# A change to a kernel

A Trainium2 kernel in raw Bass. Each change is traced through the code before it is run; then its result is given, and at the end why.

## The inputs

From the reference program:

~~~python
D_MODEL = 1024
BATCH = 1
SEQ = 512
DEPTH = 2
CHUNK = 64
N_EVEN = (DEPTH + 1) // 2
N_ODD = DEPTH // 2
D_MIX = D_MODEL
D_A = D_MIX // 2
A_HEADS = 8
A_HEAD_DIM = D_A // A_HEADS
A_CONV = 4
LRU_C = 8.0
D_B = D_MIX // 2
B_GROUPS = 8
B_GROUP_DIM = D_B // B_GROUPS
SGU_BLOCK = 128
N_HEADS = 16
HEAD_DIM = D_MODEL // N_HEADS
N_PREV_CHUNKS = 8
BAND = (N_PREV_CHUNKS + 1) * CHUNK
MAX_REL = 256
N_REL = 2 * MAX_REL + 1
D_FF = 2752
FFN_CONV = 3
EPS = 1e-6
NEG_INF = -1e30
kernel_name = "hybrid_rglru_sgu_bandattn_convffn"
~~~

The reference program's inputs, by name, type and shape:

~~~text
x: float32 [1, 512, 1024]
norm_ab: float32 [1, 1024]
w_in_ab: float32 [1, 1024, 2048]
lru_conv_w: float32 [1, 4, 512]
lru_conv_b: float32 [1, 512]
lru_gate_r_w: float32 [1, 8, 64, 64]
lru_gate_r_b: float32 [1, 512]
lru_gate_i_w: float32 [1, 8, 64, 64]
lru_gate_i_b: float32 [1, 512]
lru_lambda: float32 [1, 512]
sgu_ln_g: float32 [1, 512]
sgu_ln_b: float32 [1, 512]
sgu_w: float32 [1, 8, 128, 128]
sgu_b: float32 [1, 8, 128]
w_out_ab: float32 [1, 1024, 1024]
norm_attn: float32 [1, 1024]
w_qkv: float32 [1, 1024, 3072]
rel_bias: float32 [1, 16, 513]
w_o: float32 [1, 1024, 1024]
norm_ffn: float32 [2, 1024]
ffn_w_up: float32 [2, 1024, 5504]
ffn_conv_w: float32 [2, 3, 5504]
ffn_conv_b: float32 [2, 5504]
ffn_w_down: float32 [2, 2752, 1024]
norm_final: float32 [1024]
~~~

## The kernel

This version passes the check below. Parts that the changes do not touch are left out, as marked.

~~~python
from contextlib import ExitStack
import numpy as np
import concourse.bass as bass
from concourse import mybir
F32 = mybir.dt.float32
F32R = mybir.dt.float32r
ACT = mybir.ActivationFunctionType
ALU = mybir.AluOpType
P = 128
D = 1024
T = 512
KT = D // P
CHUNK = 64
HEADS, HD = 16, 64
PAIRS = HEADS // 2
# ... lines 16 to 26 left out
RAW = 6
RING = 3
UNIT = KT * P
# ... lines 30 to 43 left out
U_V = U_QKV
U_QK0 = U_V + 4
U_PAIR = U_QK0 + 2
U_LATE = U_PAIR + 3 * PAIRS - 3
U_WO = U_QKV + 3 * PAIRS
# ... lines 49 to 53 left out
TURNS = UNITS // RAW - 3
# ... lines 55 to 71 left out
ROOT_BANKS = [2, 5]
AG_BANKS = [3, 5, 0, 1]
SGU_BANKS = [4, 6, 7]
# ... lines 75 to 82 stand in the diff
CONV_BANKS = [3, 4]
# ... lines 84 to 89 stand in the diff
LATE_SQUARE_BANK = 6
LATE_SPLITS = {1: 2, 4: 3}
LATE_SCORE_BANKS = [[2, 0], [4, 5], [6, 7]]
# ... lines 93 to 99 stand in the diff
TURN_BANK = 4
# ... lines 101 to 107 stand in the diff
SCORE_GROUPS = [[(3, 0)], [(2, 0), (0, 384)], [(1, 0)]]
SCORE_STEPS = [(hh, i) for hh in range(2) for group in SCORE_GROUPS for i, _ in group]
P_OFF = [0, 128, 384, 768]
P_COLS = 1280
TR_GROUPS = [[(hh, i, j) for i, j in blocks] for hh in range(2)
# ... lines 113 to 115 left out
TR_EACH = len(TR_GROUPS)
# ... lines 117 to 119 left out
FIRST_UNROLLED, LAST_UNROLLED = 15 * RAW, 22 * RAW
# ... lines 121 to 130 left out
def trunk(nc, x_in, weights, params, rel_rev, ln_g, ln_b, sgu_b, gain_row, out):
    ctx = ExitStack()
    with ctx:
# ... lines 134 to 148 left out
        raw = persistent("raw", [P, RAW, UNIT], F32)
# ... lines 150 to 161 left out
        psums = small[:, 10:18]
# ... lines 163 to 211 left out
        with ExitStack() as phase:
            def att_mem(name, shape, dt):
                return phase.enter_context(nc.sbuf_tensor(name, shape, dt))
            vo = att_mem("vo", [P, PAIRS, 2, T], F32R)
# ... lines 216 to 225 left out
            p_sb = att_mem("p_sb", [P, 2, P_COLS], F32)
# ... lines 227 to 233 left out
        bank = [ctx.enter_context(nc.psum_tensor(f"bank{i}", [P, T], F32)) for i in range(8)]
# ... lines 235 to 237 left out
        raw_in = [sem(f"raw_in{i}") for i in range(RAW)]
# ... lines 239 to 266 left out
        v_mm, v_hi_done, v_lo_done, vw_mm, vw_out, wo_mm = (
            sem(n) for n in ("v_mm", "v_hi_done", "v_lo_done", "vw_mm", "vw_out", "wo_mm"))
        qkv_out, qk_hi, qk_lo, score_mm, score_out, exp_done, p_norm = (
            sem(n) for n in ("qkv_out", "qk_hi", "qk_lo", "score_mm", "score_out", "exp_done", "p_norm"))
        ptr_mm, ptr_hi, ptr_lo, av_mm, o_half, o_sum, o_hi, o_lo, rsum_inv = (
            sem(n) for n in ("ptr_mm", "ptr_hi", "ptr_lo", "av_mm", "o_half", "o_sum", "o_hi", "o_lo", "rsum_inv"))
# ... lines 273 to 278 left out
            return par[:, bass.ds(m + (C_GAIN + norm * KT), 1)] if not isinstance(m, int) \
                else par[:, C_GAIN + norm * KT + m:C_GAIN + norm * KT + m + 1]
        def lru_par(m, k):
# ... lines 282 to 307 stand in the diff
            return (TR_BANKS if c < PAIRS - 1 else LATE_TR_BANKS)[t]
        def vw_count(c, n):
            return 4 * c + [0, 2, 1, 3][n] + 1 if c < EARLY else 4 * EARLY + 2 * (c - EARLY) + n + 1
# ... lines 311 to 315 left out
        def transposed(buf, t):
            if t == TR_EACH - 1:
                return buf[:, :, 1024:1280]
            return buf[:, t // 2, 512 * (t % 2):512 * (t % 2) + 512]
        def transposed_bank(c, t):
            src = bank[tr_bank(c, t)][:]
            return src.rearrange("p (h n) -> p h n", h=2) if t == TR_EACH - 1 else src
# ... lines 323 to 332 left out
        def _(sp):
            def load_unit(c, turn=0):
                n = c + RAW * turn
                if c >= RAW or not isinstance(turn, int):
                    sp.wait_ge(w_lo, n - (RAW - 1))
                at = weights[n] if isinstance(n, int) else weights[bass.ds(n, 1)].rearrange("u p c -> (u p) c")
                sp.dma_start(raw[:, c % RAW, :], at).then_inc(raw_in[c % RAW], 16)
# ... lines 340 to 349 left out
            for c in range(U_BV[0], RAW):
                load_unit(c)
# ... lines 352 to 358 left out
            for c in range(RAW, 2 * RAW + 3):
                load_unit(c)
            sp.wait_ge(ext_done, 1)
            sp.dma_start(ext_d, ext[:]).then_inc(ext_out, 16)
            load_unit(2 * RAW + 3)
            sp.wait_ge(ext_out, 16)
            sp.dma_start(bias_d, bass.AP(ext_d.tensor, P - 1, [[EXT, HEADS], [-1, P], [1, T]])).then_inc(bias_out, 16)
            for c in range(2 * RAW + 4, 3 * RAW):
                load_unit(c)
# ... lines 368 to 374 left out
            def load_turned(c, hh):
                sp.wait_ge(p_stored[hh], 16 * c + 16)
                sp.wait_ge(av_mm, 2 * c)
                for b in range(4):
                    sp.dma_start(pt[32 * b:32 * b + 32, hh].rearrange("p (a n) -> p a n", a=4),
                                 bass.AP(p_d.tensor, hh * P * P_COLS + b * QUARTER,
                                         [[P_COLS, 32], [32 * P_COLS, 4], [1, QUARTER]])).then_inc(p_in[hh], 16)
            with sp.Fori(0, FIRST_UNROLLED // RAW - 3) as turn:
                for c in range(3 * RAW, 4 * RAW):
# ... lines 384 to 398 stand in the diff
                for c in range(3 * RAW, 4 * RAW):
                    load_unit(c, turn)
            sp.wait_ge(w_used, U_DOWN[1])
            sp.dma_start(gain_rows, bass.AP(gain_row.tensor, D // 2, [[0, P], [1, D // 2]])).then_inc(gain_in, 16)
            sp.wait_ge(blocks_done, MT_ROW)
            for c in range(RAW * (TURNS + 2), UNITS):
                load_unit(c)
                n = c - RAW * (TURNS + 2)
# ... lines 407 to 424 left out
        def _(pool):
# ... lines 426 to 430 left out
            def split_lo(c, turn=0):
                pool.wait_ge(w_hi, c + 1 + RAW * turn)
                low, high = (w[:, c % RING].rearrange("p k c -> p (k c)") for w in (wl, wh))
                nc.gpsimd.tensor_tensor(low[:, 0:FIRST], raw[:, c % RAW, 0:FIRST], high[:, 0:FIRST], ALU.subtract
                                        ).then_inc(w_half, 1)
                nc.gpsimd.tensor_tensor(low[:, FIRST:], raw[:, c % RAW, FIRST:], high[:, FIRST:],
                                        ALU.subtract).then_inc(w_lo, 1)
# ... lines 438 to 464 left out
            for c in range(4, 7):
                split_lo(c)
            conv_lo(0)
            conv_lo(1)
            split_lo(7)
            conv_lo(2)
            conv_lo(3)
            for c in range(8, 13):
                split_lo(c)
            v_split_lo(0)
            split_lo(13)
            v_split_lo(1)
            pool.wait_ge(raw_in[U_SGU % RAW], 16 * (U_SGU // RAW + 1))
            pool.wait_ge(w_lo, 14)
            pool.wait_ge(v_lo, 2)
            nc.gpsimd.memset(raw[CHUNK:P, U_SGU % RAW].rearrange("p (g i) -> p g i", g=GROUPS)[:, :, 0:CHUNK],
                             0.0).then_inc(sgu_masked, 1)
            pool.wait_ge(sgu_masked, 1)
            split_lo(14)
            split_lo(U_SGU)
            split_lo(16)
            y_split_lo(0)
            y_split_lo(1)
            split_lo(17)
            y_split_lo(2)
            y_split_lo(3)
            split_lo(18)
            y_split_lo(4)
            y_split_lo(5)
            split_lo(19)
            y_split_lo(6)
            y_split_lo(7)
            split_lo(20)
            assert U_OUT == 3 * RAW
            for c in range(U_OUT + 3, 4 * RAW):
                split_lo(c)
            with pool.Fori(1, FIRST_UNROLLED // RAW - 3) as turn:
                for c in range(3 * RAW, 4 * RAW):
                    split_lo(c, turn)
# ... lines 504 to 508 left out
            def q_split_lo(c):
                pool.wait_ge(qk_hi, 2 * c + 1)
                nc.gpsimd.tensor_tensor(ql[:], q_sb[:], qh[:], ALU.subtract).then_inc(ql_pool, 1)
# ... lines 512 to 525 stand in the diff
                    split_lo(c, turn)
            for c in range(RAW * (TURNS + 3), UNITS):
                split_lo(c)
        @block.scalar
        def _(act):
            def split_hi(c, turn=0):
                if c >= UNITS:
                    return
                act.wait_ge(raw_in[c % RAW], 16 * (c // RAW + 1) + 16 * turn)
                if c == U_SGU:
                    act.wait_ge(sgu_masked, 1)
                if c >= RING:
                    act.wait_ge(w_used, c - (RING - 1) + RAW * turn)
                nc.scalar.activation(wh[:, c % RING].rearrange("p k c -> p (k c)"), raw[:, c % RAW],
                                     ACT.Copy).then_inc(w_hi, 1)
# ... lines 541 to 556 left out
            def statistics(norm, table=None, unit=None):
# ... lines 558 to 562 left out
                if unit is not None:
                    split_hi(unit)
                act.wait_ge(spread_mm, 1)
                nc.scalar.activation(rstd[:], bank[STAT_BANK][:], ACT.Copy).then_inc(rstd_done, 1)
            def wide_statistics(norm, unit=None):
                act.wait_ge(x_acc, norm * KT + KT)
                nc.scalar.activation(acch, acc[:], ACT.Copy).then_inc(wide_hi, 1)
                if unit is not None:
                    split_hi(unit)
# ... lines 572 to 603 left out
            split_hi(4)
# ... lines 605 to 614 left out
            split_hi(6)
# ... lines 616 to 619 left out
            split_hi(7)
# ... lines 621 to 642 left out
            split_hi(8)
# ... lines 644 to 652 left out
            split_hi(9)
            for m in range(MT_A):
                nc.scalar.activation(decay[:, m], rec[:, m], ACT.Exp, scale=lru_rate[:, m:m + 1]).then_inc(decay_done, 1)
            split_hi(10)
# ... lines 657 to 664 left out
            split_hi(11)
# ... lines 666 to 674 left out
            split_hi(12)
# ... lines 676 to 692 left out
            split_hi(13)
# ... lines 694 to 698 left out
            split_hi(14)
            gelu_up(2)
            split_hi(U_SGU)
            gelu_up(3)
            gelu_gate(0)
            split_hi(16)
            split_y(0)
            gelu_gate(1)
            split_hi(17)
            for s in range(1, 5):
                split_y(s)
            split_hi(18)
            split_y(5)
            gelu_gate(2)
            split_hi(19)
# ... lines 714 to 716 left out
            split_hi(20)
            def residual_tiles(first_unit, stage):
                for m in range(KT):
                    split_hi(first_unit + m + 3)
# ... lines 721 to 723 left out
            def ffn(layer):
                base = U_UP[layer]
                def gate_up(j, turn):
                    split_hi(base + 2 * j + 3 + layer, turn)
                    if layer == 0:
                        split_hi(base + 2 * j + 4, turn)
                    act.wait_ge(conv_done[layer], 2 * j + 1 + RAW * turn)
                    nc.scalar.activation(cg[:], bank[CONV_BANKS[0]][:], ACT.Silu).then_inc(silu_done[layer], 1)
                    if layer:
                        split_hi(base + 2 * j + 5, turn)
# ... lines 734 to 740 left out
                if layer == 0:
                    split_hi(base + 2 * FF_PAIRS + 3)
# ... lines 743 to 748 left out
                def down(mm, turn):
                    for u in range(3):
                        split_hi(base + 3 * mm + u + 3, turn)
# ... lines 752 to 756 left out
                if layer == 0:
                    wide_statistics(stage + 1, U_V + 3)
                    preload(ACT.Exp)
                    split_hi(U_QK0)
# ... lines 761 to 763 left out
            def load_bias(c):
                if c >= 2:
                    act.wait_ge(score_out, 8 * (c - 1))
# ... lines 767 to 777 left out
            def split_second_v(n):
                act.wait_ge(vw_out, vw_count(EARLY - 1, n))
                nc.scalar.activation(v_part(1, n, 0), by_head(v_sum[:, n]), ACT.Copy).then_inc(v_hi_done, 1)
            def split_qk(c, which):
                act.wait_ge(qkv_out, 2 * c + which + 1)
                nc.scalar.activation((kh if which else qh)[:], (k_sb if which else q_sb)[:],
                                     ACT.Copy).then_inc(qk_hi, 1)
            def exponentials(c):
                for n, (hh, i) in enumerate(SCORE_STEPS):
                    act.wait_ge(score_out, 8 * c + n + 1)
                    blk = p_sb[:, hh, P_OFF[i]:P_OFF[i] + P * (i + 1)]
                    nc.scalar.activation(blk, blk, ACT.Exp, scale=-1.0, bias=neg_min[:, 4 * hh + i:4 * hh + i + 1],
                                         accum_out=psums[:, 4 * hh + i:4 * hh + i + 1]).then_inc(exp_done, 1)
            def split_transposed(c, t):
# ... lines 792 to 795 left out
            def half_o(c, hh):
                act.wait_ge(av_mm, 2 * c + hh + 1)
                half, other = slice(HD * hh, HD * hh + HD), slice(HD * (1 - hh), HD * (1 - hh) + HD)
                if hh == 0 and c >= 1:
                    act.wait_ge(o_lo, c)
                nc.scalar.activation(o_sb[half], bank[av_bank(c, hh)][other, :], ACT.Copy).then_inc(o_half, 1)
            def split_o(c):
                act.wait_ge(o_sum, 2 * c + 2)
                nc.scalar.activation(oh[:, c], o_sb[:], ACT.Copy).then_inc(o_hi, 1)
            def normalise(c, hh):
                act.wait_ge(rsum_inv, 2 * c + hh + 1)
                for h, i in SCORE_STEPS:
                    if h == hh:
                        blk = p_sb[:, hh, P_OFF[i]:P_OFF[i] + P * (i + 1)]
                        nc.scalar.activation(blk, blk, ACT.Copy, scale=psums[:, 4 * hh + i:4 * hh + i + 1]
                                             ).then_inc(p_norm, 1)
            def p_split_hi(c, hh):
                act.wait_ge(p_in[hh], 64 * c + 64)
                if c:
                    act.wait_ge(av_mm, 2 * c)
                for n in range(2):
# ... lines 817 to 849 stand in the diff
                split_o(c - 1)
                split_hi(unit)
                for t in range(TR_EACH):
                    split_transposed(c, t)
                split_hi(unit + 1)
                half_o(c, 0)
# ... lines 856 to 861 stand in the diff
                split_first_v(n)
            split_hi(U_PAIR)
            split_qk(0, 0)
            split_hi(U_PAIR + 1)
            split_qk(0, 1)
            split_hi(U_PAIR + 2)
            for c in range(PAIRS - 1):
                attend(c)
            attend_last(PAIRS - 1)
            for m in range(KT):
# ... lines 872 to 875 left out
                if m in LATE_SPLITS:
                    split_hi(U_UP[1] - 1 + LATE_SPLITS[m])
            wide_statistics(3, U_UP[1] + 3)
            ffn(1)
            for c in range(U_ROWS + 3, UNITS):
                split_hi(c)
# ... lines 882 to 900 left out
        def _(dve):
# ... lines 902 to 908 left out
            ts = nc.vector.tensor_scalar
# ... lines 910 to 928 left out
            def statistics(norm):
# ... lines 930 to 934 left out
                link(ts(stat, var, 1.0 / D, None, ALU.mult))
# ... lines 936 to 956 left out
            def decay_rate():
                rate = bank[LAM_BANK][:, 0:4]
                dve.wait_ge(lam_series, 1)
                link(ts(rate, lru_rate, 0.0, None, ALU.max))
                link(stt(rate, num, 2.0, rate, ALU.mult, ALU.add))
                ts(lru_rate, rate, -8.0, None, ALU.mult).then_inc(rate_done, 1)
                ts(lru_rate2, rate, -16.0, None, ALU.mult).then_inc(rate_done, 1)
# ... lines 964 to 968 left out
            link(ts(lru_rate, lam, -1.0, None, ALU.mult))
            tt(ln_var, lam, lru_rate, ALU.max).then_inc(lam_abs, 1)
            dve.wait_ge(lam_exp, 1)
            link(ts(den, num, 2.0, None, ALU.add))
# ... lines 973 to 975 left out
            link(ts(series, ratio2, 1.0 / 17, None, ALU.mult))
# ... lines 977 to 1023 left out
            link(ts(ext[:, 0:EXT_CLIP], relt[:, 0:1].to_broadcast([HEADS, EXT_CLIP]), -1.0, None, ALU.mult))
            ts(ext[:, EXT_CLIP:EXT], relt[:, 0:EXT - EXT_CLIP], -1.0, None, ALU.mult).then_inc(ext_done, 1)
# ... lines 1026 to 1029 left out
            ts(ln_var, ln_mv[:, :, 1], EPS, None, ALU.add).then_inc(ln_var_done, 1)
# ... lines 1031 to 1041 left out
            link(ts(ln_tmp, ln_tmp, -0.5, 1.5, ALU.mult, ALU.add))
# ... lines 1043 to 1108 left out
            def residual_tiles(first_unit, stage):
                for m in range(KT):
                    dve.wait_ge(w_used, first_unit + m + 1)
# ... lines 1112 to 1114 left out
            def ffn(layer):
# ... lines 1116 to 1118 left out
                def conv(t, turn, u, c, at):
                    dve.wait_ge(w_used, base + t + 1 + RAW * turn)
                    tt(u[:, 2:], bank[UP_BANKS[t % 6]][:], rstd[:], ALU.mult).then_inc(up_free[layer], 1)
                    dve.wait_ge(up_free[layer], t + 1 + RAW * turn)
                    tap = [par[:, bass.ds(at + k, 1)] if not isinstance(at, int) else par[:, at + k:at + k + 1]
                           for k in range(4)]
                    link(ts(c[:], u[:, 2:2 + T], tap[2], tap[3], ALU.mult, ALU.add))
# ... lines 1126 to 1157 left out
                def down(mm, turn):
                    m = mm + 2 * turn
                    dve.wait_ge(w_used, base_d + 3 * mm + 3 + RAW * turn)
# ... lines 1161 to 1172 left out
            def qk_evacuate(c, which):
                dve.wait_ge(w_used, (unit_k if which else unit_q)(c) + 1)
                if c >= 1:
                    if which == 0 and c > 1:
                        dve.wait_ge(ql_pool, c - 1)
                    else:
                        dve.wait_ge(qk_lo, c + which)
                ps = bank[proj_bank(c, which)]
                if which == 0:
                    stt(q_sb[:], ps[:], -(HD ** -0.5), rstd[:], ALU.mult, ALU.mult).then_inc(qkv_out, 1)
                else:
                    tt(k_sb[:], ps[:], rstd[:], ALU.mult).then_inc(qkv_out, 1)
            def qk_split_lo(c, which):
                dve.wait_ge(qk_hi, 2 * c + which + 1)
                hi, lo = (kh, kl) if which else (qh, ql)
                tt(lo[:], (k_sb if which else q_sb)[:], hi[:], ALU.subtract).then_inc(qk_lo, 1)
# ... lines 1189 to 1192 left out
            def second_v_lo(n):
                dve.wait_ge(v_hi_done, 4 + n + 1)
                tt(v_part(1, n, 1), by_head(v_sum[:, n]), v_part(1, n, 0), ALU.subtract).then_inc(v_lo_done, 1)
            def vw_evacuate(c, n):
                if n < (3 if c < EARLY else 1):
                    dve.wait_ge(vw_mm, 3 * c + n + 1 if c < EARLY else 3 * EARLY + c - EARLY + 1)
                else:
                    dve.wait_ge(w_used, unit_vw(c) + 1)
                ps = bank[vw_bank(c, n)][:]
                if c >= EARLY:
                    m = 2 * (c - EARLY) + n
                    ins = tt(x[:, m], x[:, m], ps, ALU.add)
                elif c == 0:
                    ins = ts(v_sum[:, n], ps, rstd_col[:, n:n + 1], None, ALU.mult)
                else:
                    dve.wait_ge(vw_out, vw_count(c - 1, n))
                    ins = stt(v_sum[:, n], ps, rstd_col[:, n:n + 1], v_sum[:, n], ALU.mult, ALU.add)
                ins.then_inc(vw_out, 1)
            def scores(c, g, hh):
                if g == 0 and hh == 0:
                    dve.wait_ge(bias_in[c % 2], 16 * (c // 2 + 1))
                    if c:
                        dve.wait_ge(p_stored[1], 16 * c)
                dve.wait_ge(score_mm, 6 * c + 2 * g + hh + 1)
                nc.vector.memset(gate_word[:, 3 * hh + g:3 * hh + g + 1], 0.0)
                for i, col in SCORE_GROUPS[g]:
                    n = P * (i + 1)
                    nc.vector.tensor_tensor_reduce(
                        out=p_sb[:, hh, P_OFF[i]:P_OFF[i] + n],
                        in0=bank[score_bank(c, g, hh)][:, col:col + n], in1=bias[:, c % 2, hh, T - n:T],
                        scale=1.0, scalar=3.0e38, op0=ALU.add, op1=ALU.min,
                        accum_out=neg_min[:, 4 * hh + i:4 * hh + i + 1]).then_inc(score_out, 1)
            def inverse_sums(c, hh):
                dve.wait_ge(exp_done, 8 * c + 4 * hh + 4)
                r = psums[:, 4 * hh:4 * hh + 4]
                nc.vector.reciprocal(r, r).then_inc(rsum_inv, 1)
            def normalise(c, hh):
                inverse_sums(c, hh)
                dve.wait_ge(rsum_inv, 2 * c + hh + 1)
                for h, i in SCORE_STEPS:
                    if h == hh:
                        blk = p_sb[:, hh, P_OFF[i]:P_OFF[i] + P * (i + 1)]
                        ts(blk, blk, psums[:, 4 * hh + i:4 * hh + i + 1], None, ALU.mult).then_inc(p_norm, 1)
            def turn_p(c, hh):
                dve.wait_ge(p_norm, 8 * c + 4 * hh + 4)
                if c:
                    dve.wait_ge(p_stored[hh], 16 * c)
                if hh:
                    dve.wait_ge(p_turned, 10 * (2 * c + hh))
                for i in range(4):
                    for j in range(i + 1):
                        at = 32 * (TURNED_AT[j] + i - j)
                        blk = p_sb[:, hh, P_OFF[i] + P * j:P_OFF[i] + P * j + P].rearrange("p (b c) -> p b c", b=4)
                        nc.vector.transpose(p_blocks[hh][:, :, at:at + 32], blk).then_inc(p_turned, 1)
            def transposed_split_lo(c, t):
                dve.wait_ge(ptr_hi, t + 1)
                tt(transposed(ptl, t), transposed_bank(c, t), transposed(pth, t), ALU.subtract).then_inc(ptr_lo, 1)
            def o_add(c, hh):
                dve.wait_ge(o_half, 2 * c + hh + 1)
                half = slice(HD * hh, HD * hh + HD)
                tt(o_sb[half], bank[av_bank(c, hh)][half, :], o_sb[half], ALU.add).then_inc(o_sum, 1)
            def o_split_lo(c):
                dve.wait_ge(o_hi, c + 1)
                tt(ol[:, c], o_sb[:], oh[:, c], ALU.subtract).then_inc(o_lo, 1)
            def all_scores(c):
                for hh in range(2):
                    for g in range(3):
                        scores(c, g, hh)
            def attend(c):
                all_scores(c)
                qk_evacuate(c + 1, 0)
                inverse_sums(c, 0)
# ... lines 1265 to 1272 stand in the diff
                    vw_evacuate(c, 2)
# ... lines 1274 to 1308 stand in the diff
            for n in range(4):
                first_v_lo(n)
            for which in range(2):
                qk_evacuate(0, which)
                qk_split_lo(0, which)
            for c in range(PAIRS - 1):
                attend(c)
            attend_last(PAIRS - 1)
            def late_add(m):
                if m in LATE_ENDS:
                    dve.wait_ge(w_used, U_LATE + 1 + LATE_ENDS[m])
# ... lines 1320 to 1338 left out
            ts(part_eps, row_sums, 1.0 / D, EPS, ALU.mult, ALU.add).then_inc(part_done, 1)
            dve.wait_ge(part_done, 1)
            link(ts(part_half, part_eps, -0.5, None, ALU.mult))
# ... lines 1342 to 1379 left out
        def _(pe):
# ... lines 1381 to 1384 left out
            def tiles(dst, unit, ks, first, last, src=(None, None)):
                mh, ml = src
                slot = unit % RING
                for n, k in enumerate(ks):
# ... lines 1389 to 1391 left out
            def whole(unit, b, turn=0, src=None):
                pe.wait_ge(w_lo, unit + 1 + RAW * turn)
                tiles(bank[b][:], unit, range(KT), True, True, src or (xh, xl)).then_inc(w_used, 1)
            def first_units(unit, banks, norm):
                a, b = bank[banks[0]][:], bank[banks[1]][:]
# ... lines 1397 to 1492 left out
            def gate_items(items):
                slot = U_GATES % RING
                for item in items:
# ... lines 1496 to 1500 left out
                    elif g:
# ... lines 1502 to 1530 left out
            def mix_items(items):
                slot = U_SGU % RING
                for item in items:
# ... lines 1534 to 1538 left out
                    elif item < 3:
# ... lines 1540 to 1560 left out
            def residual_start(unit, banks, src, order, ready):
                for b in range(OUT_AHEAD):
                    pe.wait_ge(w_lo, unit + b + 1)
                    for n, k in enumerate(order[:-1]):
                        if b == 0:
                            ready(n)
                        tiles(bank[banks[b]][:], unit + b, [k], n == 0, False, src)
                ready(KT - 1)
                for b in range(OUT_AHEAD):
                    tiles(bank[banks[b]][:], unit + b, [order[-1]], False, True, src).then_inc(w_used, 1)
# ... lines 1571 to 1579 left out
            def ffn(layer):
# ... lines 1581 to 1597 left out
                def k_tile(dst, m, kt, cols, turn=0):
                    u, k = divmod(kt, KT)
                    slot = (base + 3 * m + u) % RING
                    if k == 0:
                        pe.wait_ge(w_lo, base + 3 * m + u + 1 + RAW * turn)
# ... lines 1603 to 1692 left out
            def project(c, which, ks=range(KT)):
                unit = (unit_k if which else unit_q)(c)
                if ks[0] == 0:
                    pe.wait_ge(w_lo, unit + 1)
                    if which == 0 and c == 1:
# ... lines 1698 to 1704 stand in the diff
                    ins.then_inc(w_used, 1)
# ... lines 1706 to 1712 stand in the diff
                slot = unit % RING
                pe.wait_ge(w_lo, unit + 1)
                for n in range(4):
                    vw_free(c, n)
# ... lines 1717 to 1729 left out
            def early_output(c, n):
                unit = unit_vw(c)
                if n == 0:
                    pe.wait_ge(w_lo, unit + 1)
                    pe.wait_ge(o_lo, EARLY)
                output_half(bank[vw_bank(c, n)][:], unit, n, 0, range(EARLY), True, True
                            ).then_inc(w_used if n else vw_mm, 1)
            def late_output(m, ks):
                for k in ks:
                    n = LATE_STEPS.index((m, k))
                    unit, at = U_LATE + 1 + n // KT, n % KT
                    if at == 0:
                        pe.wait_ge(w_half, unit + 1)
                    if at == FIRST // P:
                        pe.wait_ge(w_lo, unit + 1)
                    ins = product(bank[RES_BANKS[2][m]][:], wh[:, unit % RING, at], wl[:, unit % RING, at],
                                  oh[:, EARLY + k], ol[:, EARLY + k], k == 0, k == EARLY - 1)
                    if at == KT - 1:
                        ins.then_inc(w_used, 1)
                    elif k == EARLY - 1:
                        ins.then_inc(wo_mm, 1)
            def scores(c):
                pe.wait_ge(qk_lo, c + 2)
                if c == 0:
                    pe.wait_ge(v_lo_done, 4)
                for g in range(3):
                    if g < 2 and c >= 2:
# ... lines 1757 to 1763 stand in the diff
                            for hh in range(2):
                                rows = slice(HD * hh, HD * hh + HD)
                                ins = nc.tensor.matmul(bank[score_bank(c, g, hh)][:, col:col + keys],
                                                       q[rows, P * i:P * i + P], k[rows, 0:keys],
                                                       start=start, stop=stop)
                                if stop and n == len(SCORE_GROUPS[g]) - 1:
                                    ins.then_inc(score_mm, 1)
# ... lines 1771 to 1776 stand in the diff
                        ins = nc.tensor.transpose(bank[tr_bank(c, t)][:, P * n:P * n + P],
                                                  p_sb[:, hh, P_OFF[i] + P * j:P_OFF[i] + P * j + P], ident[:])
                    ins.then_inc(ptr_mm, 1)
            def weighted_v(c):
# ... lines 1781 to 1787 stand in the diff
                        for p in (pth, ptl):
                            at = slice(TURNED_AT[j], TURNED_AT[j] + 4 - j)
                            turned_p = p[:, hh].rearrange("p (a n t) -> p a n t", a=4, t=32)[:, :, at]
                            ins = nc.tensor.matmul(dst[:, :, j:4], v, turned_p, start=j == 0 and p is pth,
                                                   stop=j == 3 and p is ptl)
                    ins.then_inc(av_mm, 1)
# ... lines 1794 to 1801 stand in the diff
                        nc.tensor.matmul(bank[av_bank(c, hh)][:, P * j:T], v, pth[:, hh, at], start=j == 0, stop=False)
                        ins = nc.tensor.matmul(bank[av_bank(c, hh)][:, P * j:T], v, ptl[:, hh, at],
# ... lines 1804 to 1807 left out
            project(0, 0)
            project(0, 1)
            project(1, 0, range(Q_AHEAD))
            for c in range(PAIRS - 1):
                scores(c)
# ... lines 1813 to 1855 stand in the diff
            for m in range(6):
                late_output(m, range(LATE_READY, EARLY))
            late_output(6, range(EARLY))
            pe.wait_ge(x_ready, 2 * KT + 2)
            late_output(7, range(EARLY))
# ... lines 1861 to 1864 left out
def pack_weights(w_in, gate_r, gate_i, sgu_w, w_out, w_qkv, w_o, w_up, w_down):
# ... lines 1866 to 1868 left out
    for g, w in enumerate((gate_r, gate_i)):
# ... lines 1870 to 1875 left out
    parts = [a_x, b_v[0:2], gates, b_v[2:], b_u, a_g[0:2], sgu, a_g[2:], column_tiles(w_out)]
# ... lines 1877 to 1885 left out
    parts += up(w_up[0]) + [down(w_down[0])]
    w_q, w_k = (column_tiles(w_qkv[:, D * n:D * n + D]) for n in range(2))
# ... lines 1888 to 1890 left out
    o_late = np.stack([o_tiles[m, :, EARLY + k] for m, k in LATE_STEPS], 1)
    o_late = o_late.reshape(P, 4, UNIT).transpose(1, 0, 2)
# ... lines 1893 to 1901 stand in the diff
    return np.concatenate([p.reshape(-1, P, UNIT) for p in parts], 0)
def pack_params(norms, conv_w, conv_b, lru_conv_w, lru_conv_b, r_b, i_b, lam):
# ... lines 1904 to 1942 left out
~~~

## The check

Each version is built for the chip and then run in the instruction-level simulator with its race detector on. The run must end, and the outputs must be finite and agree with the reference within bounds. A version can fail by a data race, a semaphore race, a deadlock, NaN or inf, wrong values, a read of memory that it has not written, or a refusal by the build. The simulator fills memory that was never written with NaN and refuses most reads of bytes that still belong to an earlier tile.

## Change 1, to the kernel above

~~~diff
--- before.py
+++ after.py
@@ -75,8 +75,8 @@
 OUT_AHEAD = 2
 WO_AHEAD = 5
 LATE_READY = PAIRS // 2 - 1
-LATE_STEPS = [(0, 0), (0, 1), (1, 0), (1, 1), (0, 2), (1, 2)]
-LATE_STEPS += [(m, k) for m in range(2, 6) for k in range(PAIRS // 2 - 1)] + [(m, PAIRS // 2 - 1) for m in range(6)]
+LATE_ORDER = [2, 3, 0, 1, 4, 5]
+LATE_STEPS = [(m, k) for m in LATE_ORDER for k in range(PAIRS // 2 - 1)] + [(m, PAIRS // 2 - 1) for m in range(6)]
 LATE_STEPS += [(m, k) for m in range(6, 8) for k in range(PAIRS // 2)]
 LATE_ENDS = {LATE_STEPS[n][0]: n // KT + 1 for n in range(KT - 1, 4 * KT, KT) if LATE_STEPS[n][1] == PAIRS // 2 - 1}
 UP_BANKS = [0, 1, 2, 5, 6, 7]
@@ -84,6 +84,7 @@
 ATT_PROJ_BANKS = [0, 1]
 SCORE_BANKS = [[2, 3], [4, 5], [6, 7]]
 Q_AHEAD = 5
+AV_AFTER_K = (4, 5)
 EARLY = PAIRS // 2
 V_BANKS = [0, 2, 5, 6]
 LATE_AV_BANKS = [6, 3]
@@ -93,7 +94,6 @@
 LATE_TR_BANKS = [2, 0, 4, 5, 6]
 FIRST_QK_BANKS = [1, 3]
 SPARE_BANKS = [7, 6, 3]
-EARLY_BANKS = [3, 7]
 ROW_BANKS = [0, 1, 2, 5]
 PART_BANK = 6
 SCALE_BANK = 3
@@ -101,7 +101,10 @@
 TT = T // P
 ROW_SPLIT = 16
 AV_BANKS = [2, 4]
-LAST_AV_BANKS = [7, 3]
+EARLY_AV_BANKS = [6, 5]
+LAST_AV_BANKS = [7, 5]
+EARLY_BANKS = [2, 4]
+LAST_EARLY_BANKS = [1, 3, 1, 7]
 RES_BANKS = [[6, 2] + [3, 4] * 3, [3, 4] * 4, [1, 7, 2, 0, 4, 5, 3, 7], [3, 4] * 4]
 Y_ORDER = [0, 1, 4, 5, 6, 7, 2, 3]
 SGU_FILL = [range(0, 3), range(3, 6), range(6, KT)]
@@ -282,26 +285,27 @@
             return par[:, C_LRU + 8 * m + k:C_LRU + 8 * m + k + 1]
         def tile_of(buf, m):
             return buf[:, m] if isinstance(m, int) else buf[:, bass.ds(m, 1), :]
+        def first_unit(c):
+            return U_PAIR + 3 * c - (c > EARLY)
         def unit_q(c):
-            return U_PAIR + 3 * (c - 1) if c else U_QK0
+            return first_unit(c - 1) if c else U_QK0
         def unit_k(c):
-            if c == EARLY + 1:
-                return U_PAIR + 3 * EARLY + 1
-            return U_PAIR + 3 * (c - 1) + 2 if c else U_QK0 + 1
+            return first_unit(c - 1) + 2 - (c == EARLY + 1) if c else U_QK0 + 1
         def unit_vw(c):
-            if c == EARLY:
-                return U_PAIR + 3 * EARLY + 2
-            return U_PAIR + 3 * c + 1 if c < PAIRS - 1 else U_LATE
+            if c >= PAIRS - 2:
+                return first_unit(PAIRS - 1) + c - PAIRS + 2
+            return first_unit(c + (c >= EARLY)) + 1
         def proj_bank(c, which):
             if c == 0:
                 return FIRST_QK_BANKS[which]
-            return ATT_PROJ_BANKS[(c - 1) % 2]
+            return ATT_PROJ_BANKS[which if c == EARLY + 1 else (c - 1) % 2]
         def vw_bank(c, n):
-            if c == PAIRS - 1:
-                return [1, 3][n]
-            return [ATT_PROJ_BANKS[(c + 1) % 2] if c < EARLY else SPARE_BANKS[2], *SPARE_BANKS][n]
+            if c >= EARLY:
+                return EARLY_BANKS[n] if c < PAIRS - 2 else LAST_EARLY_BANKS[2 * (c - PAIRS + 2) + n]
+            return [ATT_PROJ_BANKS[(c + 1) % 2], *SPARE_BANKS][n]
         def av_bank(c, hh):
-            return (AV_BANKS if c < PAIRS - 2 else LAST_AV_BANKS if c == PAIRS - 2 else LATE_AV_BANKS)[hh]
+            banks = AV_BANKS if c < EARLY else EARLY_AV_BANKS if c < PAIRS - 2 else LAST_AV_BANKS
+            return (banks if c < PAIRS - 1 else LATE_AV_BANKS)[hh]
         def score_bank(c, g, hh):
             return (SCORE_BANKS if c < PAIRS - 1 else LATE_SCORE_BANKS)[g][hh]
         def tr_bank(c, t):
@@ -384,15 +388,13 @@
                     load_unit(c, turn)
             n = FIRST_UNROLLED
             for c in range(PAIRS - 1):
-                while n < U_PAIR + 3 * c + 9:
+                while n < first_unit(c + 1) + RAW:
                     load_unit(n)
                     n += 1
                 store_blocks(c, 0)
                 store_blocks(c, 1)
-                for hh in range(2):
-                    load_unit(n + hh)
-                    load_turned(c, hh)
-                n += 2
+                load_turned(c, 0)
+                load_turned(c, 1)
             for c in range(n, LAST_UNROLLED):
                 load_unit(c)
             with sp.Fori(LAST_UNROLLED // RAW - 3, TURNS - 1) as turn:
@@ -512,14 +514,15 @@
             for c in range(FIRST_UNROLLED, U_PAIR + 3):
                 split_lo(c)
             for c in range(PAIRS - 1):
-                unit = U_PAIR + 3 * (c + 1)
+                unit = first_unit(c + 1)
                 q_split_lo(c + 1)
                 split_lo(unit)
                 split_lo(unit + 1)
                 p_split_lo(c, 0)
-                split_lo(unit + 2)
+                if c != EARLY - 1:
+                    split_lo(unit + 2)
                 p_split_lo(c, 1)
-            for c in range(U_PAIR + 3 * PAIRS, LAST_UNROLLED):
+            for c in range(first_unit(PAIRS), LAST_UNROLLED):
                 split_lo(c)
             with pool.Fori(LAST_UNROLLED // RAW - 3, TURNS) as turn:
                 for c in range(3 * RAW, 4 * RAW):
@@ -817,33 +820,32 @@
                     at = slice(2 * QUARTER * n, 2 * QUARTER * n + 2 * QUARTER)
                     nc.scalar.activation(pth[:, hh, at], pt[:, hh, at], ACT.Copy).then_inc(p_hi, 1)
             def attend(c):
-                unit = U_PAIR + 3 * (c + 1)
+                unit = first_unit(c + 1)
                 load_bias(c + 1)
                 exponentials(c)
                 normalise(c, 0)
                 normalise(c, 1)
                 split_qk(c + 1, 0)
                 split_hi(unit)
-                if c == EARLY:
+                if c in AV_AFTER_K:
                     split_qk(c + 1, 1)
                 if c:
                     half_o(c - 1, 0)
                     half_o(c - 1, 1)
-                if c == EARLY:
+                split_hi(unit + 1)
+                if c:
                     split_o(c - 1)
-                split_hi(unit + 1)
-                if c and c != EARLY:
-                    split_o(c - 1)
+                if c not in AV_AFTER_K:
+                    split_qk(c + 1, 1)
                 if c == EARLY:
                     for n in range(4):
                         split_second_v(n)
-                if c != EARLY:
-                    split_qk(c + 1, 1)
                 p_split_hi(c, 0)
-                split_hi(unit + 2)
+                if c != EARLY - 1:
+                    split_hi(unit + 2)
                 p_split_hi(c, 1)
             def attend_last(c):
-                unit = U_PAIR + 3 * (c + 1)
+                unit = first_unit(c + 1)
                 exponentials(c)
                 half_o(c - 1, 0)
                 half_o(c - 1, 1)
@@ -856,6 +858,7 @@
                 half_o(c, 1)
                 split_o(c)
                 split_hi(unit + 2)
+                split_hi(unit + 3)
             load_bias(0)
             split_hi(U_QK0 + 1)
             for n in range(4):
@@ -1265,8 +1268,6 @@
                 if c < EARLY:
                     vw_evacuate(c, 0)
                 inverse_sums(c, 1)
-                if c == EARLY:
-                    qk_evacuate(c + 1, 1)
                 turn_p(c, 0)
                 turn_p(c, 1)
                 if c < EARLY:
@@ -1274,35 +1275,38 @@
                     vw_evacuate(c, 1)
                     vw_evacuate(c, 3)
                 elif c > EARLY:
-                    vw_evacuate(c, 0)
-                    vw_evacuate(c, 1)
-                if c == EARLY:
+                    vw_evacuate(c - 1, 0)
+                    vw_evacuate(c - 1, 1)
+                if c in AV_AFTER_K:
+                    qk_evacuate(c + 1, 1)
                     qk_split_lo(c + 1, 1)
                 if c:
                     o_add(c - 1, 0)
                     o_add(c - 1, 1)
-                if c != EARLY:
+                if c not in AV_AFTER_K:
                     qk_evacuate(c + 1, 1)
                 if c:
                     o_split_lo(c - 1)
+                if c not in AV_AFTER_K:
+                    qk_split_lo(c + 1, 1)
                 if c == EARLY:
                     for n in range(4):
                         second_v_lo(n)
-                    vw_evacuate(c, 0)
-                    vw_evacuate(c, 1)
-                else:
-                    qk_split_lo(c + 1, 1)
             def attend_last(c):
-                vw_evacuate(c, 0)
                 all_scores(c)
-                vw_evacuate(c, 1)
                 normalise(c, 0)
+                vw_evacuate(PAIRS - 2, 0)
                 normalise(c, 1)
+                vw_evacuate(PAIRS - 2, 1)
                 o_add(c - 1, 0)
                 o_add(c - 1, 1)
                 o_split_lo(c - 1)
-                for t in range(TR_EACH):
+                for t in range(3):
                     transposed_split_lo(c, t)
+                vw_evacuate(PAIRS - 1, 0)
+                for t in range(3, TR_EACH):
+                    transposed_split_lo(c, t)
+                vw_evacuate(PAIRS - 1, 1)
                 o_add(c, 0)
                 o_add(c, 1)
                 o_split_lo(c)
@@ -1698,7 +1702,9 @@
                         pe.wait_ge(v_lo_done, 1)
                     elif which == 0 and c > 1:
                         pe.wait_ge(vw_out, vw_count(min(c - 2, EARLY - 1), 0))
-                    elif c:
+                        if c == EARLY + 2:
+                            pe.wait_ge(qkv_out, 2 * c)
+                    elif c and c != EARLY + 1:
                         pe.wait_ge(qkv_out, 2 * c + 1)
                 ins = tiles(bank[proj_bank(c, which)][:], unit, ks, ks[0] == 0, ks[-1] == KT - 1, (xh, xl))
                 if ks[-1] == KT - 1:
@@ -1706,7 +1712,7 @@
             def vw_free(c, n):
                 if n == 0:
                     pe.wait_ge(qkv_out, 2 * c + 2)
-                if n or c >= EARLY:
+                if n:
                     pe.wait_ge(score_out, 8 * c + 8)
             def second_v(c):
                 unit = unit_vw(c)
@@ -1757,7 +1763,7 @@
                         pe.wait_ge(o_sum, 2 * c - 3 + g)
                     if g == 0 and c >= 1:
                         pe.wait_ge(ql_pool, c)
-                        pe.wait_ge(vw_out, 4 * c if c <= EARLY else 4 * EARLY + 2 * (c - EARLY))
+                        pe.wait_ge(vw_out, 4 * c if c <= EARLY else 4 * EARLY + 2 * (c - EARLY - 1))
                     for n, (i, col) in enumerate(SCORE_GROUPS[g]):
                         keys = P * (i + 1)
                         for q, k, start, stop in ((qh, kh, True, False), (qh, kl, False, False), (ql, kh, False, True)):
@@ -1771,6 +1777,8 @@
             def transpose_p(c):
                 pe.wait_ge(score_out, 8 * c + 8)
                 for t, blocks in enumerate(TR_GROUPS):
+                    if t == 3:
+                        pe.wait_ge(vw_out, vw_count(c - 1, 1))
                     if t in (0, 2):
                         pe.wait_ge(p_norm, 8 * c + 2 * t + 4)
                     for n, (hh, i, j) in enumerate(blocks):
@@ -1781,7 +1789,7 @@
                 pe.wait_ge(v_lo_done, 4 if c < EARLY else 8)
                 pe.wait_ge(p_lo, 4 * c + 4)
                 for hh in range(2):
-                    pe.wait_ge(score_out, 8 * c + 9 + 2 * hh if c < PAIRS - 2 else 8 * c + 16)
+                    pe.wait_ge(score_out, 8 * c + 9 + 2 * hh if c < EARLY else 8 * c + 16)
                     dst = bank[av_bank(c, hh)][:].rearrange("p (i a t) -> p a i t", i=4, a=4)
                     for j in range(4):
                         v = vo[:, c, hh, P * j:P * j + P]
@@ -1794,8 +1802,6 @@
             def weighted_v_last(c):
                 pe.wait_ge(ptr_lo, TR_EACH)
                 for hh in range(2):
-                    if hh:
-                        pe.wait_ge(vw_out, vw_count(c, 1))
                     for j in range(4):
                         v = vo[:, c, hh, P * j:P * j + P]
                         at = slice(KEY_OFF[j], KEY_OFF[j] + T - P * j)
@@ -1813,43 +1819,38 @@
                 project(c + 1, 0, range(Q_AHEAD, KT))
                 if c < EARLY:
                     second_v(c)
-                if c > EARLY:
+                elif c > EARLY:
                     for n in range(2):
-                        vw_free(c, n)
-                        early_output(c, n)
-                if c and c != EARLY:
+                        pe.wait_ge(score_out, 8 * c + 1 + 2 * n)
+                        early_output(c - 1, n)
+                if c in AV_AFTER_K:
+                    project(c + 1, 1)
                     weighted_v(c - 1)
-                project(c + 1, 1)
-                if c == EARLY:
-                    weighted_v(c - 1)
+                else:
+                    project(c + 1, 1, range(KT // 2))
+                    if c:
+                        weighted_v(c - 1)
+                    project(c + 1, 1, range(KT // 2, KT))
                 if c < PAIRS - 2:
                     project(c + 2, 0, range(Q_AHEAD))
-                    if c == EARLY:
-                        for n in range(2):
-                            vw_free(c, n)
-                            early_output(c, n)
-                else:
-                    pe.wait_ge(vw_out, vw_count(c, 0))
-                    early_output(c + 1, 0)
             c, ready = PAIRS - 1, range(LATE_READY)
+            early_output(c - 1, 0)
             scores(c)
-            early_output(c, 1)
-            pe.wait_ge(o_lo, c - 1)
-            pe.wait_ge(vw_out, vw_count(c, 0))
-            late_output(0, range(2))
-            pe.wait_ge(vw_out, vw_count(c, 1))
+            early_output(c - 1, 1)
             weighted_v(c - 1)
             transpose_p(c)
-            pe.wait_ge(o_sum, 2 * c)
-            late_output(1, range(2))
+            early_output(c, 0)
+            pe.wait_ge(o_sum, 2 * c - 1)
+            early_output(c, 1)
             pe.wait_ge(o_lo, c)
-            late_output(0, range(2, 3))
-            late_output(1, range(2, 3))
             pe.wait_ge(ptr_lo, 1)
             late_output(2, ready)
             pe.wait_ge(ptr_lo, 2)
             late_output(3, ready)
             weighted_v_last(c)
+            pe.wait_ge(vw_out, vw_count(c, 0))
+            late_output(0, ready)
+            late_output(1, ready)
             late_output(4, ready)
             late_output(5, ready)
             pe.wait_ge(o_lo, PAIRS)
@@ -1893,9 +1894,10 @@
     between = list(v_units[1]) + list(o_early)
     parts += [v_units[0], w_q[0:1], w_k[0:1]]
     for c in range(PAIRS - 1):
-        second, third = between[c][None], w_k[c + 1:c + 2]
-        parts += [w_q[c + 1:c + 2]] + ([third, second] if c == EARLY else [second, third])
-    parts += [between[PAIRS - 1][None], o_late]
+        parts += [w_q[c + 1:c + 2], w_k[c + 1:c + 2]]
+        if c != EARLY:
+            parts.insert(-1, between[c - (c > EARLY)][None])
+    parts += [o[None] for o in between[PAIRS - 2:]] + [o_late]
     ff_rows = np.concatenate([w_down[1], w_down[1][FF_PAIRS * P:]], 0)[:, D // 2:]
     parts += up(w_up[1]) + [down(w_down[1])[0:3 * MT_ROW]]
     parts += [ff_rows.reshape(FF_KT // 2, 2, P, D // 2).transpose(0, 2, 1, 3)]
~~~

### Trace

1. Hunks in order.
- Constants: `LATE_STEPS` starts with m = 2, 3, 0, 1, 4, 5. New are `AV_AFTER_K`, `EARLY_AV_BANKS = [6, 5]`, `LAST_AV_BANKS = [7, 5]`, `EARLY_BANKS = [2, 4]` and `LAST_EARLY_BANKS = [1, 3, 1, 7]`. `LATE_TR_BANKS = [2, 0, 4, 5, 6]` is an unchanged context line.
- Unit and bank functions: `first_unit`, `unit_q/k/vw`, `proj_bank`, `vw_bank`, `av_bank`.
- SP: the load schedule over `raw`, `w_lo`.
- Pool: units split per pair, with one dropped at c = 3.
- ACT: order of `split_qk`, `half_o`, `split_o`, `split_hi`; one more `split_hi` in `attend_last`.
- DVE: early outputs evacuated one pair later; new order in `attend` and `attend_last`.
- PE: waits in `project`, `vw_free`, `scores`, `transpose_p`, `weighted_v`, `weighted_v_last`; new main order.
- Packing: the unit order in DRAM.

2. Unit numbers, relative to U_PAIR. `first_unit` gives 0, 3, 6, 9, 12, 14, 17, 20, 23 for c = 0..8. q1..q7 are 0, 3, 6, 9, 12, 14, 17. k1..k7 are 2, 5, 8, 11, 13, 16, 19. vw0..vw7 are 1, 4, 7, 10, 15, 18, 20, 21. Packing: c = 0 yields q, between[0], k through `parts.insert(-1, ...)`; c = 4 yields q5, k5 at 12 and 13; c = 5 yields q6, between[4], k6 at 14..16; c = 6 yields 17..19; the last two are 20, 21, and `o_late` starts at 22 = U_LATE + 1. The numbers match, and the PE consumes them in that order.

3. Does any split go missing? Pool c = 3 splits 12, 13; c = 4 splits 14..16; c = 6 splits 20..22; the tail starts at 23. ACT does the same, and `attend_last` splits 23..26. Since U_LATE + 1 + 4 = 26 is the first up unit, and `LATE_SPLITS` continues at `U_UP[1] + 1`, nothing is skipped.

4. Can SP stall? At c it loads up to first_unit(c+1)+5, waiting for `w_lo` of unit first_unit(c+1)-1. For c = 3 that is unit 11, split by Pool in iteration 2 after `p_split_lo(2, 0)`, whose `load_turned(2, 0)` SP has already issued. For c = 4 it is 13, split at the start of Pool's iteration 3. For c = 6 it is 19, split in iteration 5. No cycle here.

5. ACT against PE at c = 4: `split_qk(5, 1)` needs `qkv_out` 12, DVE's `qk_evacuate(5, 1)`, which needs `project(5, 1)` on unit 13. That runs before `weighted_v(3)`, and ACT's `half_o(3, ...)` follows. At c = 6, `half_o(5, ...)` comes before `split_qk(7, 1)`; the PE puts `weighted_v(5)` between the halves of `project(7, 1)`, and DVE adds o before evacuating k. Consistent.

6. Projection banks. k5 goes to bank 1 with no wait in `project`. Its last holder is k4, and `scores(4)` waited for `qk_lo` 6, which follows k4's evacuation. q6 takes bank 1 after `qkv_out` 12, when k5 is out. q7 takes bank 0, free since q5. Closed.

7. Middle banks. `early_output(4, n)` writes banks 2, 4 after `score_out` 41 and 43, the counts after head 0's groups 0 and 1. `scores(6)` waits `vw_out` 16 + 2 = 18, both evacuations. `weighted_v(4)` writes 6, 5 after `score_out` 48; `scores(6)` waits `o_sum` 9 and then 10 before groups 0 and 1, so bank 5 is free for group 1 and bank 6 for group 2. For `scores(7)` the counts are `vw_out` 20 and `o_sum` 11, 12. All close.

8. Tail, first pieces. `early_output(6, 0)` goes to bank 1 (k6 gone), `early_output(6, 1)` to bank 3 (`scores(6)` was read before `qk_lo` 9). `weighted_v(6)` waits `score_out` 64 and writes `av_bank(6, ·)` = 7 and 5. Bank 5's score reads are complete.

9. Does `transpose_p(7)` respect bank 5? `tr_bank(7, t)` returns `LATE_TR_BANKS[t]`: 2, 0, 4, 5, 6. So t = 3 transposes into bank 5, which `weighted_v(6)` has just filled for hh = 1. Its readers are ACT's `half_o(6, 1)` and DVE's `o_add(6, 1)`, which reads `bank[av_bank(c, hh)][half, :]`. The waits before t = 3 are:
- `score_out` 64;
- `p_norm` 60 at t = 0 and 64 at t = 2;
- the new `vw_out` wait, `vw_count(6, 1)` = 16 + 4 + 1 + 1 = 22.

DVE's `attend_last` order is `normalise(c, 0)`, `vw_evacuate(6, 0)`, `normalise(c, 1)`, `vw_evacuate(6, 1)`, and only then `o_add(c - 1, 0)` and `o_add(c - 1, 1)`. Both `p_norm` 64 and `vw_out` 22 are reached before `o_add(6, 1)` is issued. Neither says anything of ACT's read either, since DVE first waits for ACT's `o_half` 14 in `o_add(6, 1)`. `o_sum` 14 is what would cover bank 5; the only `o_sum` wait is `pe.wait_ge(o_sum, 2 * c - 1)` = 13, placed after the transposes and covering bank 7. The previous `LAST_AV_BANKS = [7, 3]` kept bank 5 out of this. The t = 3 wait covers bank 3, which t = 3 does not use. So the PE write and two reads of bank 5 are unordered. The Trainium skill's PSUM page says that a TensorE write and another engine's access to one bank and quadrant at once is a collision that hardware does not arbitrate.

10. Remaining tail. `early_output(7, 0)` reuses bank 1 after `vw_out` 22: fine. `early_output(7, 1)` takes bank 7 after `o_sum` 13: fine. `late_output(2)` and `late_output(3)` take banks 2 and 0 after `ptr_lo` 1 and 2. `weighted_v_last` takes 6, 3 after `ptr_lo` 5. `late_output(0)` takes bank 1 after `vw_count(7, 0)` = 23. `late_output(1)` takes `RES_BANKS[2][1]` = 7, where `early_output(7, 1)` lies; its evacuation is `vw_out` 24, issued by DVE after the last `transposed_split_lo`. `late_output` itself waits only on `w_half` and `w_lo`, and `ptr_lo` 5 precedes that evacuation. So a second unordered pair exists on bank 7, later than the first.

11. Could the transposes be a deadlock instead? No wait on the path from `scores(7)` to t = 3 depends on `o_add(6)`; DVE reaches `vw_evacuate(6, 1)` from work the PE has already issued. The kernel runs on into the overwrite.

12. Forecast: unit numbering and middle pairs hold up. The first fault met is the transpose group t = 3 into bank 5 without a wait for `o_sum` 14; the unordered pair exists on every schedule and a race detector should report it. The bank 7 overwrite by `late_output(1)` ranks second. Wrong values could follow, but the race is expected first.

Verdict before the run: it fails with a data race (chance of passing: 4 in 100).

### Result

The version failed with a data race.

~~~text
PsumBankConflict: PSUM bank conflict (core 0): Activation READ(bank5) and the earlier PE WRITE(bank5) both use PSUM bank 5, partitions 0-31, and nothing orders them: the earlier instruction is PE instruction #3191 and engine Activation is only synchronized with PE instructions through #3175.
Prior Instruction I-6440 :  PE Matmult out=[dt.float32@bank5_set+384:[[512, 128], [1, 128]]] in=[dt.float32@ident_set:[[128, 128], [1, 128]], dt.float32@p_sb_set+2432:[[2560, 128], [1, 128]]] start_tensor_calc=True stop_tensor_calc=True is_transpose=True tile_size=(128, 128) tile_position=(0, 0)  update:S[ptr_mm]++1
Current Instruction I-1839 : ACT Activation wait:S[av_mm]>=14 out=[dt.float32@o_sb_set+32768:[[512, 64], [1, 512]]] in=[dt.float32@bank5_set:[[512, 64], [1, 512]], 0, 1, 0] func=ActivationFunctionType.Copy  update:S[o_half]++1
~~~

## Trying a fix

Step 9 found it: PE #3191 is a `transpose_p(7)` transpose into bank 5, unordered with ACT's `half_o(6, 1)` read after `av_mm` 14. Bank 3 is the one that the t = 3 wait frees, so transpose there. Step 10's bank 7 slip needs `vw_out` 24.

~~~diff
--- before.py
+++ after.py
@@ -92,5 +92,5 @@
 LATE_SPLITS = {1: 2, 4: 3}
 LATE_SCORE_BANKS = [[2, 0], [4, 5], [6, 7]]
-LATE_TR_BANKS = [2, 0, 4, 5, 6]
+LATE_TR_BANKS = [2, 0, 4, 3, 6]
 FIRST_QK_BANKS = [1, 3]
 SPARE_BANKS = [7, 6, 3]
@@ -1851,4 +1851,5 @@
             pe.wait_ge(vw_out, vw_count(c, 0))
             late_output(0, ready)
+            pe.wait_ge(vw_out, vw_count(c, 1))
             late_output(1, ready)
             late_output(4, ready)
~~~

Bank 3 holds only `early_output(6, 1)` before t = 3, and `vw_out` 22 proves it evacuated. `weighted_v_last` reuses banks 6 and 3 after `ptr_lo` 5; `late_output(5)` takes bank 5 after `o_lo` 7. The new wait for 24 cannot deadlock: DVE's evacuation needs only transposes and `early_output(7, 1)`, all issued earlier. The remaining risk is a hidden fault in left-out lines, such as `late_add`'s counts. Chance of passing: 85 in 100.

The patched version passed the check.

The run confirms that the two edits together pass, not on a chip. The first cures the reported fault; the second orders `late_output(1)` after `vw_evacuate(7, 1)`, and no run tested it alone. "DVE's evacuation needs only transposes and `early_output(7, 1)`" is false: in queue order it also follows `o_add`, `o_split_lo` and `transposed_split_lo`, which wait for ACT's `o_half`, `o_hi` and `ptr_hi`. The body of `split_transposed` is left out, so that these waits close no cycle rests on the patched run, which ended.

## Why change 1 failed

The rule comes from the code and the message: a PE write to a bank must be ordered, directly or through other waits, after every earlier read by another engine of that bank in the quadrants that it writes. Before the change, `LAST_AV_BANKS = [7, 3]` kept that pair's outputs out of bank 5.

A run on a chip could go wrong as well: the Trainium skill's PSUM page says such a collision is not arbitrated, and the reads could also get transposed data (not run).

The trace in hindsight. The forecast was right, and step 9 decided it. One phrase in step 9 is false, "the only `o_sum` wait is `pe.wait_ge(o_sum, 2 * c - 1)` = 13": `scores(7)` also waits for `o_sum` 11 and 12, as step 7 states. Neither reaches 14, so the finding stands.

Step 10's second race, on bank 7, is right by the code, but the failing run stopped before it. The patched version adds the wait for `vw_out` 24, so no run showed that race. The patched version also passed through the middle pairs of step 7, and its outputs agreed with the reference within bounds.

To carry over. When a change moves an output to another PSUM bank, list every other use of that bank, and check that the moved write and the next write there are each ordered, directly or through other waits, after the other engines' earlier accesses to the same quadrants of the bank. A wait that covers only the readers of a different bank does not do this.
